# A change to a kernel

A Trainium2 kernel in raw Bass. Each change is traced through the code before it is run; then its result is given, and at the end why.

## The inputs

From the reference program:

~~~python
D_MODEL = 1024
BATCH = 1
SEQ = 256
DEPTH = 2
RET_HEADS = 4
RET_QK_DIM = 128
RET_V_DIM = 256
MLSTM_HEADS = 4
MLSTM_QK_DIM = 128
MLSTM_V_DIM = 256
CONV_WIDTH = 4
CHUNK = 128
D_FF = -(-8 * D_MODEL // (3 * 256)) * 256
ROPE_BASE = 10000.0
NORM_EPS = 1e-5
DEEPNORM_ALPHA = (2 * DEPTH) ** 0.25
DEEPNORM_BETA = (8 * DEPTH) ** -0.25
RET_QK = RET_HEADS * RET_QK_DIM
RET_V = RET_HEADS * RET_V_DIM
ML_QK = MLSTM_HEADS * MLSTM_QK_DIM
ML_V = MLSTM_HEADS * MLSTM_V_DIM
IN_SIZES = (RET_QK, RET_QK, RET_V, RET_V, 2 * ML_QK, ML_V, ML_V, MLSTM_HEADS, MLSTM_HEADS, D_MODEL, D_MODEL)
IN_BETA = (1.0, 1.0, DEEPNORM_BETA, 1.0, 1.0, DEEPNORM_BETA, 1.0, 1.0, 1.0, 1.0, 1.0)
IN_OFFSETS = tuple(int(o) for o in np.cumsum(IN_SIZES)[:-1])
D_IN = int(sum(IN_SIZES))
HEAD_DIM = 64
D_MIX = D_MODEL
N_HEADS_TOTAL = D_MIX // HEAD_DIM
N_HEADS_DIL = N_HEADS_TOTAL // 2
N_LRU_BLOCKS = N_HEADS_TOTAL // 4
N_HEADS_SB = N_HEADS_TOTAL // 4
W_DIL = N_HEADS_DIL * HEAD_DIM
def setup_inputs(seed=0):
    out = dict(first_inputs(seed))
    for name, value in second_inputs(seed + 1).items():
        if name != "x":
            out[name + "_2"] = value
    return out
def setup_inputs(seed=0):
    import zlib
    import numpy as np
    out = dict(_drawn_inputs(seed))
    spreads = {}
    factors = {'b_merge': 8.0,
     'conv_b': 8.0,
     'ret_norm_g': 8.0,
     'mlstm_norm_g': 8.0,
     'norm_gain_2': 4.582,
     'conv_b_2': 3.469,
     'gate_a_b_2': 33.561,
     'gate_x_b_2': 22.343}
    for name, (base, spread) in spreads.items():
        noise = np.random.default_rng([zlib.crc32(name.encode()), seed]).standard_normal(out[name].shape)
        drawn = base * np.exp(spread * noise) if base else spread * noise
        out[name] = __import__('jax').numpy.asarray(drawn.astype(out[name].dtype))
    for name, factor in factors.items():
        out[name] = (out[name] * factor).astype(out[name].dtype)
    return out
~~~

## The kernel

This version passes the check below. Parts that the changes do not touch are left out, as marked.

~~~python
from contextlib import ExitStack
import numpy as np
import concourse.bass as bass
from concourse import mybir
F32 = mybir.dt.float32
F32R = mybir.dt.float32r
ALU = mybir.AluOpType
ACT = mybir.ActivationFunctionType
AX = mybir.AxisListType
P = 128
S = 256
D = 1024
DEPTH = 2
H = 4
DV = 256
# ... lines 16 to 23 left out
LINE = 64
# ... lines 25 to 41 left out
def constants():
# ... lines 43 to 51 left out
    dec = np.where(rel[None] >= 0, np.exp(lg[:, None, None] * np.maximum(rel, 0)[None]), 0.0) * 128.0 ** -0.5
# ... lines 53 to 77 left out
def units_of(A):
    out = []
    def cols(w, c0, n, skew=0):
# ... lines 81 to 153 left out
def tables(units):
    at, end, half, n, h, u = {}, {}, {}, 0, 0, 0
    for l in range(DEPTH):
        for name in B1:
            at[name, l], n = n, n + 1
            u += 1 if name == "gate" else 5 if (name, l) == ("mv0", 0) else 6 if name in ("dn0", "dn1") else 2
            end[name, l] = u
            if name in ("out1", "ff0", "ff1", "dn1") or (l == 1 and name in ("mv0", "mv1")):
# ... lines 162 to 185 left out
def program(nc, A, out):
# ... lines 187 to 193 left out
    top = ExitStack()
    with top:
        def sb(name, shape, dt=F32, ctx=top):
            return ctx.enter_context(nc.sbuf_tensor(name, shape, dt))
        def sem(name):
            return top.enter_context(nc.semaphore(name))
        cst = sb("cst", [P, NCST])
        par = sb("par", [P, DEPTH, NPAR])
        pick = sb("pick", [P, 8], F32R)
        sb("gap_par", [P, 40])
        raw = [sb(f"raw{i}", [P, KU * 512]) for i in range(RAW)]
        wh = [sb(f"wh{i}", [P, KU * 512 + LINE], F32R) for i in range(RING)]
        wl = [sb(f"wl{i}", [P, KU * 512 + LINE], F32R) for i in range(RING)]
        X = sb("X", [P, 2, D])
        xh = sb("xh", [P, 8, S], F32R)
        xl = sb("xl", [P, 8, S], F32R)
        rows2 = sb("rows2", [P, D])
        small = sb("small", [P, 256])
        hb = sb("hb", [P, DEPTH, 16])
        ls = sb("ls", [P, 8, 4])
        areas = ExitStack()
        with areas:
            a1 = lambda n, s, d=F32: sb(n, s, d, areas)
            mqk = a1("mqk", [P, 8, S])
            mv = a1("mv", [P, 2, H, 258])
            a1("gap", [P, LINE - 16])
            rqT = a1("rqT", [P, H, S])
            rkT = a1("rkT", [P, H, S])
            rv = a1("rv", [P, 2, D])
            hml = a1("hml", [P, 2, D])
            hret = a1("hret", [P, 2, D])
            ga = a1("ga", [P, 8, S])
# ... lines 226 to 231 stand in the diff
            orh, orl = a2("orh", [P, 8, S]), a2("orl", [P, 8, S])
            mxh, mxl = a2("mxh", [P, 8, S]), a2("mxl", [P, 8, S])
        with ExitStack() as areas:
            a3 = lambda n, s, d=F32R: sb(n, s, d, areas)
            hdh, hdl = a3("hdh", [P, 22, S]), a3("hdl", [P, 22, S])
        with ExitStack() as areas:
            sb("pad1", [P, 14400], F32, areas)
            rows = sb("rows", [P, 2, D], F32, areas)
        with ExitStack() as areas:
            sb("pad3", [P, 14400 + 2 * S], F32, areas)
            msplit = sb("msplit", [P, S], F32R, areas)
        with ExitStack() as areas:
            a4 = lambda n, s, d=F32: sb(n, s, d, areas)
# ... lines 245 to 253 left out
            zz = a4("zz", [P, H, 384])
            tp = [a4(f"tp{i}", [P, 384]) for i in range(5)]
        with ExitStack() as areas:
            sb("pad6", [P, 14848], F32, areas)
            gw = sb("gw", [P, 4, P], F32, areas)
        with ExitStack() as areas:
            sb("pad2", [P, 4096], F32, areas)
            ee = sb("ee", [P, H, 384], F32, areas)
        with ExitStack() as areas:
            sb("pad4", [P, 4096], F32, areas)
            eel = sb("eel", [P, H, 384], F32R, areas)
            below, ones = sb("below", [P, P], F32R, areas), sb("ones", [P, P], F32R, areas)
            sb("pad5", [P, 256], F32, areas)
            eeh = sb("eeh", [P, H, 384], F32R, areas)
        ps = [top.enter_context(nc.psum_tensor(f"ps{i}", [P, 512], F32)) for i in range(8)]
        s_raw = [sem(f"s_raw{i}") for i in range(RAW)]
        s_first = [sem(f"s_first{u}") for u in range(HEAD)]
        s_hi, s_lo, s_used, s_half = sem("s_hi"), sem("s_lo"), sem("s_used"), sem("s_half")
        s_free = [sem(f"s_free{i}") for i in range(4)]
        s_fill = [sem(f"s_fill{i}") for i in range(4)]
        s_drain = [sem(f"s_drain{i}") for i in range(4)]
        s_cst, s_par, s_x, s_warm, s_gw, s_row, s_row2, s_out, s_last = (
            sem(n) for n in ("s_cst", "s_par", "s_x", "s_warm", "s_gw", "s_row", "s_row2", "s_out", "s_last"))
        s_xT = [sem(f"s_xT{q}") for q in range(3)]
        s_xh, s_xl, s_xn, s_rm = sem("s_xh"), sem("s_xl"), sem("s_xn"), sem("s_rm")
# ... lines 279 to 286 stand in the diff
            sem("s_mixed"), sem("s_mixh"), sem("s_mix"), sem("s_gate"), sem("s_ffm"), sem("s_hidh"), sem("s_hid"), sem("s_hbias"))
        s_rope, s_den, s_prob, s_silu, s_yraw, s_yh, s_y = (
            sem("s_rope"), sem("s_den"), sem("s_prob"), sem("s_silu"), sem("s_yraw"), sem("s_yh"), sem("s_y"))
        s_ln, s_tail, s_stick, s_conv2, s_lra, s_lre, s_lrv, s_lrs = (
            sem("s_ln"), sem("s_tail"), sem("s_stick"), sem("s_conv2"), sem("s_lra"), sem("s_lre"), sem("s_lrv"), sem("s_lrs"))
        def C(name, a=0, b=None, rows_=P):
            o, n = CST[name]
            return cst[0:rows_, o + a:o + (n if b is None else b)]
# ... lines 295 to 297 left out
        ident = C("ident")
# ... lines 299 to 301 left out
        tok_half = lambda t: slice(P * t, P * t + P)
        col_half = lambda c: slice(512 * c, 512 * c + 512)
        def main(name, l):
            g = AT[name, l]
            return ps[2 * (g % 2)], ps[2 * (g % 2) + 1]
# ... lines 307 to 333 left out
        negM, tri = C("negm"), C("ptri")
        dall = hret[:, :, :].rearrange("p t c -> p (t c)")
        dd_of = lambda h: dall[:, 384 * h:384 * h + 384]
# ... lines 337 to 350 left out
        early = rv[:, :, :].rearrange("p t c -> p (t c)"), hret[:, :, :].rearrange("p t c -> p (t c)")
# ... lines 352 to 356 left out
        def sync(sp):
            for u in range(NU):
# ... lines 359 to 370 left out
                if u == 7:
                    sp.dma_start(cst[:, :], A["cst"]).then_inc(s_cst, 16)
                if u == 18:
                    sp.dma_start(X[:, :, :], A["x"].rearrange("(t p) c -> p t c", p=P)).then_inc(s_x, 16)
            for t in range(2):
                for c in range(2):
# ... lines 377 to 380 left out
                    sp.dma_start(out[P * t:P * t + P, col_half(c)], xn(t)[:, col_half(c)]).then_inc(s_out, 16)
            sp.wait_ge(s_out, 64)
        def gpsimd(pool):
            def power(o, in_, n, before, v, after):
                pool.wait_ge(before, v)
                pool.tensor_tensor(o, in_, C("mhalf", 0, n), ALU.pow).then_inc(after, 1)
# ... lines 387 to 390 left out
            pool.wait_ge(s_cst, 16)
# ... lines 392 to 417 left out
        def tensor(pe):
# ... lines 419 to 424 left out
            def mm(o, a, b, start):
                return pe.matmul(o, a, b, start=start, stop=False, skip_group_check=True)
# ... lines 427 to 525 left out
            def pair(a, b, l, ready, after, third, fifth):
                unit = [take() for _ in range(3)]
                for t in range(2):
                    bank = open_bank(a, l, t)
                    half_k(t, bank, xh, xl, ready, 0, unit[0], False)
                    half_k(t, bank, xh, xl, ready, KU, unit[1], True)
                    if t == 1:
                        third()
                    half_k(t, open_bank(b, l, t), xh, xl, ready, 0, unit[2], False, after if t == 0 else None)
                last = take()
                for t in range(2):
                    half_k(t, main(b, l)[t], xh, xl, ready, KU, last, True)
                    if t == 0:
                        fifth()
            def turn_x(l, tag, t, v, src, seen, q):
                bank, fill = open_aux(f"{tag}{t}{q}", l)
                pe.wait_ge(seen, v + 2 * t + q + 1)
                for g in range(4):
                    r = pe.transpose(bank[:, tok_half(g)], src[:, P * (4 * q + g):P * (4 * q + g) + P], ident)
                r.then_inc(fill, 1)
            def gate(l):
# ... lines 547 to 549 left out
                for k in range(nk):
                    both = wh[u % RING][:, P * k:P * k + P]
                    mm(bank[:, 0:S], both, xh[:, k, :], k == 0)
                    r = mm(bank[:, 0:S], both, xl[:, k, :], False)
                r.then_inc(s_used, 1)
            def gate_turn(l):
                bank, fill = open_aux("gt", l)
                if l == 0:
                    pe.wait_ge(s_cst, 16)
                main_done("gate", l, 0)
                for t in range(2):
                    r = mm(bank[:, 8 * t:8 * t + 8], g8[:, tok_half(t)], C("fold"), t == 0)
                r.then_inc(fill, 1)
            def gate_sums(l):
                bank, fill = open_aux("gm", l)
                pe.wait_ge(s_logf, l + 1)
                for t in range(2):
                    mm(bank[:, tok_half(t)], irep[:, tok_half(t)], ident, t == 0)
                mm(bank[:, 0:S], frep[:, 0:P], tri, False)
                mm(bank[:, P:S], frep[:, P:S], tri[:, 0:P], False).then_inc(fill, 1)
                bank, fill = open_aux("gb", l)
                mm(bank[:, 0:4], tri[:, 0:P], fcol[:, 0, :], True)
                mm(bank[:, 4:8], tri[:, P:S], fcol[:, 0, :], False)
                mm(bank[:, 4:8], tri[:, 0:P], fcol[:, 1, :], False).then_inc(fill, 1)
            def gate_floor(l):
                bank = aux("gb", l)[0]
                pe.wait_ge(s_gcol, l + 1)
                for t in range(2):
                    r = mm(bank[:, 4 * t:4 * t + 4], msplit[:, tok_half(t)], pick[:, 0:4], False)
# ... lines 579 to 582 left out
            def ml_scores(l, h):
                bank, fill = open_aux(f"s{h}", l)
                pe.wait_ge(s_mqk, l + 1)
                mm(bank[:, 0:S], mqk[:, 4 + h, 0:P], mqk[:, h, :], True)
                mm(bank[:, S:S + P], mqk[:, 4 + h, P:S], mqk[:, h, P:S], False).then_inc(fill, 1)
            def ml_values(l, h, t):
                bank, fill = open_aux(f"v{h}{t}", l)
                if t == 0:
                    aux_done(f"s{h}", l)
                if h == 0 and t == 0:
                    main_done("mv1", l, 0)
# ... lines 594 to 600 stand in the diff
                if h == 0:
                    pe.wait_ge(s_rot, 4 * l + 4)
                mm(bank[:, 0:S], rkT[:, h, 0:P], rqT[:, h, :], True)
                mm(bank[:, S:S + P], rkT[:, h, P:S], rqT[:, h, P:S], False).then_inc(fill, 1)
            def ret_values(l, h):
                bank, fill = open_aux(f"rp{h}", l)
# ... lines 607 to 616 stand in the diff
                if kp == 0:
                    pe.wait_ge(s_gated, seen)
                for k2 in range(2):
                    for t in range(2):
                        k = 2 * kp + k2
                        r = pe.transpose(bank[:, S * k2 + P * t:S * k2 + P * t + P], src[:, t, tok_half(k)], ident)
                r.then_inc(fill, 1)
# ... lines 624 to 641 left out
            def hidden_turn(l, j, t):
                bank, fill = open_aux(f"f{j}{t}", l)
                main_done(f"ff{j}", l, t)
                for k in range(2):
                    r = pe.transpose(bank[:, tok_half(k)], tmp[2 + t][:, tok_half(k)], ident)
# ... lines 647 to 654 left out
            nothing = lambda: None
            pe.wait_ge(s_warm, 1)
            for n in range(5):
                mm(ps[7][:, 0:S], gb[:, 0, 0:P], gb[:, 0, :], n == 0)
            for l in range(DEPTH):
                xw = x_whole(2 * l)
                one = lambda name, lh, ll, ready, mode, nu=2: group(SIDE1, steps, name, l, nu, lh, ll, ready, mode)
                if l == 0:
                    one("mv0", xh, xl, xw, "tok", 5)
                    one("mv1", xh, xl, xw, "tok")
                else:
                    pair("mv0", "mv1", l, x_part(2), lambda q: turn_x(0, "xb", 1, 4, X[:, 1, :], s_xn, q), nothing, nothing)
                gate(l)
                one("mqk0", xh, xl, xw, "col")
                one("mqk1", xh, xl, xw, "col")
                for name in ("rv0", "rv1"):
# ... lines 671 to 681 left out
                pair("ff0", "ff1", l, x_part(2 * l + 1), lambda q: turn_x(l, "xa", 1, 8 * l, X[:, 1, :], s_xn, q),
# ... lines 683 to 698 left out
            def dil_scores(l, pr):
# ... lines 700 to 702 left out
                for hh in range(2):
# ... lines 704 to 706 left out
                    mm(bank[:, P:P + S], q_[:, P:S], k_[:, :], False).then_inc(fill, 1)
# ... lines 708 to 725 left out
            def stick_scores(l, g):
                for h in (2 * g, 2 * g + 1):
# ... lines 728 to 734 left out
                    mm(bank[:, S:S + P], k_[:, P:S], q_[:, P:S], False).then_inc(fill, 1)
# ... lines 736 to 828 left out
            for l in range(DEPTH):
                tag, at = ("xb", 1) if l == 0 else ("2x", 0)
                one = lambda name, mode: group(SIDE2, steps2, name, l, 2, xh, xl, x_whole(4 + l), mode)
                pair("q", "k", l, x_part(4 + l), lambda q: turn_x(at, tag, 1, 4 * l, xn(1), s_rm, q), nothing, nothing)
# ... lines 833 to 837 left out
                project(l, nothing if l == DEPTH - 1 else lambda: [turn_x(0, "2x", 0, 4, xn(0), s_rm, q) for q in range(2)])
            assert use == NU
        def scalar(act):
# ... lines 841 to 846 left out
            def highs(upto):
                nonlocal high
                while high < min(upto, NU):
# ... lines 850 to 854 left out
                    if units[u][1] == 8:
                        hi, _, src = gate_columns_of(u)
                        act.activation(hi, src, ACT.Copy).then_inc(s_hi, 1)
                    else:
                        act.activation(stretch(wh, u, 0, m), source(u)[:, 0:m], ACT.Copy).then_inc(s_hi, 1)
# ... lines 860 to 863 left out
            def own(r):
                nonlocal count
                count += 1
                r.then_inc(s_act, 1)
                act.wait_ge(s_act, count)
            def main_full(name, l, t=1):
                act.wait_ge(*done(name, l, t))
            def freed_by(name, l, t):
                return freed(name, l, t)[0]
# ... lines 873 to 884 left out
            def split_x(tag, l, t, v):
                for q in range(2):
                    bank, fill, drained, n = aux(f"{tag}{t}{q}", l)
                    act.wait_ge(fill, n + 1)
                    act.activation(xh[:, 4 * q:4 * q + 4, tok_half(t)], bank[:, :].rearrange("p (k t) -> p k t", k=4), ACT.Copy).then_inc(s_xh, 1)
            def nle():
                act.preload_act_table_set("natural_log_exp_and_others")
            def exp_set():
# ... lines 893 to 900 stand in the diff
            def floor_of_max(l):
                act.wait_ge(s_gbias, l + 1)
                bank, _, drained, _ = aux("gb", l)
                act.activation(gcol[:, 1, :, :], bank[:, 0:8].rearrange("p (t h) -> p t h", t=2), ACT.Exp).then_inc(drained, 1)
            def decay(l, h):
                _, _, drained, n = aux(f"d{h}", l)
                act.wait_ge(drained, n + 1)
                act.activation(dd_of(h), dd_of(h), ACT.Exp).then_inc(s_dec, 1)
            def conv_bias(l, i, j):
                if j == 0:
                    name, o0 = f"mqk{i}", PAR["convw"][0] + 16 * i
                    main_full(name, l)
                    banks = main(name, l)
# ... lines 914 to 916 left out
                    r.then_inc(s_conv, 1)
            def silu_qk(l):
                act.preload_act_table_set("silu_and_others")
                free, v = freed("mqk1", l, 1)
                act.wait_ge(free, v + 1)
                act.activation(mqk[:, :, :], mqk[:, :, :], ACT.Silu).then_inc(s_mqk, 1)
            def ml_values(l, h, t):
                bank, _, drained, _ = aux(f"v{h}{t}", l)
                k = 2 * h + t
                act.wait_ge(s_vstat, 8 * l + k + 1)
                act.activation(small[:, 160 + k:161 + k], bank[:, 256:257], ACT.Abs)
                act.activation(hml[:, t, DV * h:DV * h + DV], bank[:, 0:256], ACT.Copy).then_inc(drained, 1)
# ... lines 929 to 935 stand in the diff
                    bank = main("r" + which, l)[b]
                    if which == "k":
                        act.wait_ge(s_rot, 4 * l + b + 1)
                    act.activation(tmp[3 + b][0:64, :], bank[64:P, :], ACT.Copy)
                    act.activation(tmp[3 + b][64:P, :], bank[0:64, :], ACT.Copy).then_inc(s_swap, 1)
            def ret_values(l, h):
                bank, _, drained, _ = aux(f"rp{h}", l)
                act.wait_ge(s_rstat, 4 * l + h + 1)
                act.activation(hret[:, :, DV * h:DV * h + DV], bank[:, :].rearrange("p (t d) -> p t d", t=2), ACT.Copy).then_inc(drained, 1)
            def merge_gate(l, dst, name, b0, o0):
                main_full(name, l)
                banks = main(name, l)
                if l == 0:
                    act.wait_ge(s_hbias, 1)
                for j in range(4):
                    r = act.activation(dst[:, b0 + j, :], banks[j // 2][:, S * (j % 2):S * (j % 2) + S], ACT.Tanh,
                                       bias=hb[:, l, o0 + b0 + j:o0 + b0 + j + 1], scale=0.5)
                    if j % 2 == 1:
                        r.then_inc(freed_by(name, l, j // 2), 1)
            def out_gate(l, i):
                name = ("rg0", "rg1", "mo0", "mo1")[i]
                main_full(name, l)
                for t in range(2):
                    if i:
                        act.wait_ge(s_gated, 8 * l + 2 * (i - 1) + t + 1)
                    bank, free = main(name, l)[t], freed_by(name, l, t)
                    if i < 2:
                        act.activation(tmp[t][:, :], bank[:, :], ACT.Silu).then_inc(free, 1)
                    else:
                        act.activation(tmp[t][:, :], bank[:, :], ACT.Tanh, scale=0.5).then_inc(free, 1)
            def spread(l, tag, kp, dst, gain):
                bank, fill, _, n = aux(f"{tag}{kp}", l)
                act.wait_ge(fill, n + 1)
                for k2 in range(2):
                    k = 2 * kp + k2
                    r = act.activation(dst[:, k, :], bank[:, S * k2:S * k2 + S], ACT.Copy, scale=R(gain, l, k, k + 1))
                r.then_inc(s_sph, 1)
            def mix_high(l, c):
                act.wait_ge(s_mixed, 2 * l + c + 1)
                act.activation(mxh[:, 4 * c:4 * c + 4, :], ga[:, 4 * c:4 * c + 4, :], ACT.Copy).then_inc(s_mixh, 1)
            def first_ff(l, j, t):
# ... lines 977 to 980 left out
                act.activation(tmp[t][:, 0:256], main(f"ff{j}", l)[t][:, 0:256], ACT.Silu).then_inc(s_gate, 1)
            def hidden_turn(l, j, t):
                bank, fill, drained, n = aux(f"f{j}{t}", l)
                act.wait_ge(fill, n + 1)
                act.activation(hdh[:, 2 * j:2 * j + 2, tok_half(t)], bank[:, 0:256].rearrange("p (k t) -> p k t", k=2), ACT.Copy).then_inc(s_hidh, 1)
            def hidden(l, j):
                name = f"ff{j}"
                main_full(name, l)
                a_, b_ = tmp[(2 * j) % 4], tmp[(2 * j + 1) % 4]
                if j >= 4:
                    act.wait_ge(s_hid, 9 * l + j - 3)
                act.activation(a_[:, :], main(name, l)[0][:, :], ACT.Silu).then_inc(freed_by(name, l, 0), 1)
                free, v = freed(name, l, 1)
                act.wait_ge(free, v + 1)
                act.activation(hdh[:, 2 * j:2 * j + 2, :].rearrange("p k t -> p (k t)"), b_[:, :], ACT.Copy).then_inc(s_hidh, 1)
            def squares(t, ready, value, rest):
                act.wait_ge(ready, value)
                act.activation(rest, X[:, t, 0:512], ACT.Square, scale=D ** -0.5, accum_out=st6[:, t, 0, 0:1]).then_inc(s_sq, 1)
# ... lines 999 to 1010 left out
            def pair(ev_a, ev_b, l, after, third, fifth):
                take(3)
                highs(use - 3 + RING)
                ev_a(0)
                after()
                ev_a(1)
                highs(use - 1 + RING)
                third()
                take()
                highs(use - 1 + RING)
                ev_b(0)
                fifth()
                ev_b(1)
            nle()
            for q, (k0, n) in enumerate(FIRST):
                act.wait_ge(s_xT[q], 16)
                act.activation(xh[:, k0:k0 + n, :], xT[:, k0:k0 + n, :], ACT.Copy).then_inc(s_xh, (1, 1, 2)[q])
# ... lines 1028 to 1034 left out
            nothing = lambda: None
# ... lines 1036 to 1074 left out
            def copy_q(l, t):
                main_full("q", l, t)
                act.activation(qk2[:, t, 0:8, :], main("q", l)[t][:, :].rearrange("p (h d) -> p h d", h=8), ACT.Copy,
                               scale=-0.125).then_inc(freed_by("q", l, t), 1)
            def copy_k(l, t):
                main_full("k", l, t)
                act.activation(qk2[:, t, 8:16, :], main("k", l)[t][:, :].rearrange("p (h d) -> p h d", h=8), ACT.Copy).then_inc(freed_by("k", l, t), 1)
            def rope_turn(l, c):
                for t in range(2):
                    bank, fill, drained, n = aux(f"2r{c}{t}", l)
                    act.wait_ge(fill, n + 1)
                    act.activation(qkT[:, 4 * c:4 * c + 4, tok_half(t)], bank[:, :].rearrange("p (g c) -> p g c", g=4), ACT.Copy).then_inc(drained, 1)
# ... lines 1087 to 1095 left out
            def dil_turn(l, pr):
                for hh in range(2):
                    bank, fill, drained, n = aux(f"2T{2 * pr + hh}", l)
                    act.wait_ge(fill, n + 1)
                    act.activation(probT[hh], bank[:, 0:384], ACT.Copy).then_inc(drained, 1)
            def y_high(k):
                act.activation(yh[:, k, :], sg2[:, k, :], ACT.Copy).then_inc(s_yh, 1)
# ... lines 1103 to 1106 left out
            def copy_av(l):
                main_full("av", l)
                for t in range(2):
                    act.activation(av[:, t, :], main("av", l)[t][:, :], ACT.Copy).then_inc(freed_by("av", l, t), 1)
# ... lines 1111 to 1116 left out
            def copy_cqk(l):
                main_full("cqk", l)
                for b in range(2):
                    act.activation(cqk[:, 2 * b:2 * b + 2, :].rearrange("p k t -> p (k t)"), main("cqk", l)[b][:, :], ACT.Copy).then_inc(
# ... lines 1121 to 1128 left out
            def stick_log(l):
                nle()
                for g in range(2):
                    act.activation(fe[g], fe[g], ACT.Ln, bias=C("ptri", 255, 256)).then_inc(s_ln, 1)
# ... lines 1133 to 1174 left out
            def stick_gate(l):
                main_full("cvg", l)
                bv, bg = main("cvg", l)
                act.activation(cv[:, :, :], bv[:, :].rearrange("p (t c) -> p t c", t=2), ACT.Copy).then_inc(freed_by("cvg", l, 0), 1)
# ... lines 1179 to 1182 left out
            for l in range(DEPTH):
# ... lines 1184 to 1203 left out
                for t in range(2):
# ... lines 1205 to 1210 left out
                    if end_of_all(l, t):
                        act.wait_ge(s_last, 1)
                        act.wait_ge(s_rms, 6)
                        act.activation(xn(t)[:, 0:512], xn(t)[:, 0:512], ACT.Copy, scale=rsd[:, t:t + 1]).then_inc(s_last, 1)
        def vector(dve):
# ... lines 1216 to 1222 left out
            def lows(upto):
                nonlocal low
                while low < min(upto, limit, NU):
# ... lines 1226 to 1229 left out
                    if n == 8:
                        hi, lo, src = gate_columns_of(u)
                        dve.tensor_tensor(lo, src, f32(hi), ALU.subtract).then_inc(s_lo, 2)
                    else:
                        dve.tensor_tensor(stretch(wl, u, a, nk * n), source(u)[:, a:nk * n], f32(stretch(wh, u, a, nk * n)),
                                          ALU.subtract).then_inc(s_lo, 1 if a else 2)
                    low += 1
            def first_half_low():
                nonlocal halved, limit
                u = low
                if u < high:
# ... lines 1241 to 1243 left out
                    dve.tensor_tensor(stretch(wl, u, 0, m), source(u)[:, 0:m], f32(stretch(wh, u, 0, m)), ALU.subtract).then_inc(s_lo, 1)
# ... lines 1245 to 1253 left out
            def own(r):
                nonlocal count
                count += 1
                r.then_inc(s_vec, 1)
                return count
            def after(n):
                dve.wait_ge(s_vec, n)
            def main_full(name, l, t=1):
                dve.wait_ge(*done(name, l, t))
            def freed_by(name, l, t):
                return freed(name, l, t)[0]
# ... lines 1265 to 1285 left out
            def log_series(f, e_, z, z2, s_, v, part):
                if part == 0:
                    dve.wait_ge(s_exp, v)
                    after(own(dve.tensor_scalar(z, e_, 2.0, None, ALU.add)))
# ... lines 1290 to 1292 left out
                    after(own(dve.tensor_scalar(s_, z2, 2.0 / 15, 2.0 / 13, ALU.mult, ALU.add)))
                for n in (11, 9) if part == 0 else (7, 5, 3):
                    after(own(dve.tensor_tensor(s_, s_, z2, ALU.mult)))
                    after(own(dve.tensor_scalar(s_, s_, 2.0 / n, None, ALU.add)))
                if part == 1:
                    after(own(dve.tensor_tensor(s_, s_, z2, ALU.mult)))
                    after(own(dve.tensor_scalar(s_, s_, 2.0, None, ALU.add)))
                    after(own(dve.tensor_tensor(s_, s_, z, ALU.mult)))
                    after(own(dve.scalar_tensor_tensor(out=f, in0=f, scalar=0.0, in1=s_, op0=ALU.min, op1=ALU.subtract)))
            def split_x(tag, l, t, v):
                for q in range(2):
                    bank, drained = aux_full(f"{tag}{t}{q}", l)
                    dve.wait_ge(s_xh, 4 * v + 2 * t + q + 1)
                    hi, lo = xh[:, 4 * q:4 * q + 4, tok_half(t)], xl[:, 4 * q:4 * q + 4, tok_half(t)]
                    dve.tensor_tensor(lo, bank[:, :].rearrange("p (k t) -> p k t", k=4), f32(hi), ALU.subtract).then_inc(drained, 1)
# ... lines 1308 to 1317 left out
            def running_max(l):
                bank, drained = aux_full("gm", l)
                after(own(dve.tensor_tensor_scan(mrow, bank[:, 0:S], C("negm"), 0.0, ALU.max, ALU.max)))
                after(own(dve.tensor_copy(msplit[:, :], mrow)))
                dve.tensor_tensor(msplit[64:P, :], mrow[64:P], f32(msplit[64:P, :]), ALU.subtract).then_inc(drained, 1)
                if l == 0:
                    own(dve.tensor_copy(pick[:, 0:4], C("pick")))
                bank, _ = aux_full("gb", l)
                dve.tensor_tensor(gcol[:, 0, :, :], icol, bank[:, 0:8].rearrange("p (t h) -> p t h", t=2), ALU.add).then_inc(s_gcol, 1)
            def decay(l, h):
                bank, drained = aux_full(f"d{h}", l)
                dve.wait_ge(s_gcol, l + 1)
                dd = dd_of(h)
                dve.scalar_tensor_tensor(out=dd[:, 0:S], in0=bank[:, 0:S], scalar=gcol[:, 0, 0, h:h + 1], in1=negM, op0=ALU.add, op1=ALU.min)
                dve.scalar_tensor_tensor(out=dd[:, S:S + P], in0=bank[:, P:S], scalar=gcol[:, 0, 1, h:h + 1], in1=negM[:, 0:P],
                                         op0=ALU.add, op1=ALU.min).then_inc(drained, 1)
            def conv_tap(l, i, j):
# ... lines 1335 to 1337 left out
                if j == 1:
                    dve.wait_ge(s_conv, 2 * l + i + 1)
                else:
                    after(count)
                for m in range(4):
                    o, x_ = mqk[:, 4 * i + m, s:S], main(name, l)[m // 2][:, S * (m % 2):S * (m % 2) + S - s]
                    r = dve.scalar_tensor_tensor(out=o, in0=x_, scalar=par[:, l, o0 + 4 * m + tap:o0 + 4 * m + tap + 1], in1=o,
                                                 op0=ALU.mult, op1=ALU.add)
                    if j == 3 and m % 2 == 1:
# ... lines 1347 to 1357 stand in the diff
                dve.bn_stats(small[:, 96 + 6 * k:102 + 6 * k], bank[:, 0:256]).then_inc(s_vstat, 1)
            def ml_variance(l):
                dve.wait_ge(s_vstat, 8 * l + 8)
                for k in range(8):
                    r = dve.bn_aggr(mva[:, k, :], small[:, 96 + 6 * k:102 + 6 * k])
                own(r)
                _, _, drained, n = aux("v31", l)
# ... lines 1365 to 1370 left out
                dve.tensor_scalar(mstd, mstd, LN_EPS, None, ALU.add).then_inc(s_mvar, 1)
            def ml_normal(l):
                dve.wait_ge(s_mstd, l + 1)
                after(own(dve.scalar_tensor_tensor(out=mstd, in0=mstd, scalar=0.5, in1=den8, op0=ALU.mult, op1=ALU.mult)))
                after(own(dve.scalar_tensor_tensor(out=mneg, in0=mva[:, :, 0], scalar=-1.0, in1=mstd, op0=ALU.mult, op1=ALU.mult)))
                for k in range(8):
                    o = hml[:, k % 2, DV * (k // 2):DV * (k // 2) + DV]
                    r = dve.tensor_scalar(o, o, mstd[:, k:k + 1], mneg[:, k:k + 1], ALU.mult, ALU.add)
                own(r)
            def rotate(l, which):
                name, dst = "r" + which, rqT if which == "q" else rkT
                cos, sin = (C(n).unsqueeze(1).broadcast_to([P, 2, S]) for n in ("cosr", "sinr"))
                for b in range(2):
                    o, other = dst[:, 2 * b:2 * b + 2, :], tmp[3 + b][:, :].rearrange("p (h t) -> p h t", h=2)
                    dve.wait_ge(s_swap, 4 * l + 2 * (which == "k") + b + 1)
                    dve.tensor_tensor(o, main(name, l)[b][:, :].rearrange("p (h t) -> p h t", h=2), cos, ALU.mult).then_inc(freed_by(name, l, b), 1)
                    after(own(dve.tensor_tensor(other, other, sin, ALU.mult)))
                    main_done(name, l, b)
# ... lines 1389 to 1397 stand in the diff
                    k = 2 * h + t
                    r = dve.bn_stats(small[:, 184 + 6 * k:190 + 6 * k], bank[:, DV * t:DV * t + DV])
                r.then_inc(s_rstat, 1)
            def ret_variance(l):
                dve.wait_ge(s_rstat, 4 * l + 4)
                for k in range(8):
                    r = dve.bn_aggr(rva[:, k, :], small[:, 184 + 6 * k:190 + 6 * k])
                after(own(r))
                dve.tensor_scalar(rstd8, rva[:, :, 1], LN_EPS, None, ALU.add).then_inc(s_rvar, 1)
            def ret_normal(l):
# ... lines 1408 to 1411 left out
                for k in range(8):
                    o = hret[:, k % 2, DV * (k // 2):DV * (k // 2) + DV]
                    r = dve.tensor_scalar(o, o, rstd8[:, k:k + 1], rneg[:, k:k + 1], ALU.mult, ALU.add)
                own(r)
            def out_gate(l, i):
                name = ("rg0", "rg1", "mo0", "mo1")[i]
                for t in range(2):
# ... lines 1419 to 1421 left out
                    o = (hret if i < 2 else hml)[:, t, col_half(i % 2)]
                    if i < 2:
                        dve.tensor_tensor(o, o, tmp[t][:, :], ALU.mult).then_inc(s_gated, 1)
                    else:
                        dve.scalar_tensor_tensor(out=o, in0=tmp[t][:, :], scalar=1.0, in1=o, op0=ALU.add, op1=ALU.mult).then_inc(s_gated, 1)
            def spread(l, tag, kp, hi, lo, gain, v):
                bank, drained = aux_full(f"{tag}{kp}", l)
                dve.wait_ge(s_sph, v)
                for k2 in range(2):
                    k = 2 * kp + k2
                    r = dve.scalar_tensor_tensor(out=lo[:, k, :], in0=bank[:, S * k2:S * k2 + S], scalar=R(gain, l, k, k + 1),
                                                 in1=f32(hi)[:, k, :], op0=ALU.mult, op1=ALU.subtract)
                r.then_inc(drained, 1)
            def merge(l, name, dst, c):
                main_full(name, l)
                for b in range(2):
                    o = dst[:, 4 * c + 2 * b:4 * c + 2 * b + 2, :].rearrange("p k t -> p (k t)")
                    dve.scalar_tensor_tensor(out=o, in0=o, scalar=1.0, in1=main(name, l)[b][:, :], op0=ALU.add,
                                             op1=ALU.mult).then_inc(freed_by(name, l, b), 1)
                if dst is gb:
# ... lines 1442 to 1444 left out
                    dve.tensor_tensor(o, o, o2, ALU.add).then_inc(s_mixed, 1)
                    dve.wait_ge(s_mixh, 2 * l + c + 1)
                    dve.tensor_tensor(mxl[:, 4 * c:4 * c + 4, :], o, f32(mxh[:, 4 * c:4 * c + 4, :]), ALU.subtract).then_inc(s_mix, 1)
            def residual(l, name, t, c, a):
                main_full(name, l, t)
                o = X[:, t, col_half(c)]
                dve.scalar_tensor_tensor(out=o, in0=o, scalar=a, in1=main(name, l)[t][:, :], op0=ALU.mult, op1=ALU.add).then_inc(
                    freed_by(name, l, t), 1)
# ... lines 1453 to 1462 left out
            def square_sum(x_, start_, sum_):
                return dve.tensor_tensor_reduce(x_[0], x_[1], x_[1], 1.0 / D, start_, ALU.mult, ALU.add, sum_)
            def mean_square(t, n, x_ready):
# ... lines 1466 to 1468 left out
                dve.tensor_tensor(rsd[:, t:t + 1], st6[:, t, 0, 0:1], rsd[:, t:t + 1], ALU.add).then_inc(s_ms, 1)
# ... lines 1470 to 1494 left out
            def normal(l, name, t, a, eps, n):
# ... lines 1496 to 1499 left out
                dve.tensor_scalar(rsd[:, t:t + 1], mv2[:, t, 1:2], eps, None, ALU.add).then_inc(s_var, 1)
# ... lines 1501 to 1505 left out
                for c in range(2):
                    after(count - 1 + c)
                    o = X[:, t, col_half(c)]
                    dve.scalar_tensor_tensor(out=o, in0=o, scalar=rsd[:, t:t + 1], in1=rows[:, 1, col_half(c)], op0=ALU.mult,
                                             op1=ALU.add).then_inc(s_xn, 1)
                if n == 4:
                    mean_square(t, t + 1, lambda: dve.wait_ge(s_xn, 12 + 2 * t + 2))
            def first_ff(l, j, t):
# ... lines 1514 to 1517 left out
                dve.tensor_tensor(tmp[2 + t][:, 0:256], tmp[t][:, 0:256], main(name, l)[t][:, 256:512], ALU.mult).then_inc(freed_by(name, l, t), 1)
            def hidden_turn(l, j, t):
                bank, drained = aux_full(f"f{j}{t}", l)
                dve.wait_ge(s_hidh, 13 * l + 2 * j + t + 1)
                hi, lo = hdh[:, 2 * j:2 * j + 2, tok_half(t)], hdl[:, 2 * j:2 * j + 2, tok_half(t)]
                dve.tensor_tensor(lo, bank[:, 0:256].rearrange("p (k t) -> p k t", k=2), f32(hi), ALU.subtract).then_inc(drained, 1)
            def hidden(l, j):
# ... lines 1525 to 1528 left out
                dve.tensor_tensor(b_[:, :], a_[:, :], main(name, l)[1][:, :], ALU.mult).then_inc(freed_by(name, l, 1), 1)
                dve.wait_ge(s_hidh, 13 * l + j + 3)
                flat2 = lambda a: a[:, 2 * j:2 * j + 2, :].rearrange("p k t -> p (k t)")
                dve.tensor_tensor(flat2(hdl), b_[:, :], f32(flat2(hdh)), ALU.subtract).then_inc(s_hid, 1)
# ... lines 1533 to 1558 left out
            def pair(ev_a, ev_b, l, turn, third, fifth):
                for i in range(3):
                    take()
                    lows(high)
                    highs(use - 1 - i + RING)
                ev_a(0)
                lows(high)
                turn()
                lift()
                lows(high)
                ev_a(1)
                lows(high)
                highs(use - 1 + RING)
                third()
                lows(high)
                take()
                lows(high)
                highs(use - 1 + RING)
                ev_b(0)
                fifth()
                lows(high)
                ev_b(1)
                lows(high)
# ... lines 1582 to 1593 left out
            for q, (k0, n) in enumerate(FIRST):
                dve.wait_ge(s_xh, (1, 2, 4)[q])
                dve.tensor_tensor(xl[:, k0:k0 + n, :], xT[:, k0:k0 + n, :], f32(xh[:, k0:k0 + n, :]), ALU.subtract).then_inc(s_xl, (1, 1, 2)[q])
                raise_high((2, 3, 4)[q])
                lows((2, 3, 4)[q])
            steps = {
                "gt": gate_columns, "lam": lambda_log, "ls1": lambda l: log_series(f8, *w8, l + 2, 0), "ls2": forget_log, "scan": running_max, "d": decay,
                "conv": conv_tap, "s": ml_scores, "v": ml_values, "hm1": ml_variance, "hm2": ml_normal,
                "rs": ret_scores, "rp": ret_values, "rn1": ret_variance, "rn2": ret_normal,
                "or": lambda l, kp: spread(l, "or", kp, orh, orl, "retg", 8 * l + kp + 1),
                "om": lambda l, kp: spread(l, "om", kp, omh, oml, "mlg", 8 * l + kp + 5), "f": hidden_turn,
            }
# ... lines 1606 to 1625 stand in the diff
                    one(name)
                for i, name in enumerate(("rg0", "rg1", "mo0", "mo1")):
                    one(name, lambda: out_gate(l, i))
                for c in range(2):
                    one(f"yr{c}", lambda: merge(l, f"yr{c}", ga, c))
                for c in range(2):
                    one(f"ym{c}", lambda: merge(l, f"ym{c}", gb, c))
                one("out0", lambda: first_columns(l, "out0", 2 * ALPHA))
                by_half("out1", l, 0, 2, lambda t: normal(l, "out1", t, 2 * ALPHA, 4 * LN_EPS, 2 * l + 1), lambda: split_x("xa", l, 0, 2 * l + 1))
                pair(lambda t: first_ff(l, 0, t), lambda t: first_ff(l, 1, t), l, lambda: split_x("xa", l, 1, 2 * l + 1),
# ... lines 1636 to 1639 left out
                by_half("dn1", l, 4 - l, 2 + l, lambda t: normal(l, "dn1", t, ALPHA, LN_EPS, 2 * l + 2), lambda: split_x("xb", l, 0, 2 * l + 2))
            def rope(l):
                main_done("k", l, 1)
                x1, x2 = qk2[:, :, :, 0:8], qk2[:, :, :, 8:16]
                c_ = C("c2").rearrange("p (t c) -> p t c", t=2).unsqueeze(2).broadcast_to([P, 2, 16, 8])
                s_ = C("s2").rearrange("p (t c) -> p t c", t=2).unsqueeze(2).broadcast_to([P, 2, 16, 8])
# ... lines 1646 to 1650 left out
                dve.tensor_tensor(x1, q4[0], q4[1], ALU.subtract)
                dve.tensor_tensor(x2, q4[2], q4[3], ALU.add).then_inc(s_rope, 1)
            def dil_scores(l, pr):
                for h in (2 * pr, 2 * pr + 1):
                    bank, drained = aux_full(f"2S{h}", l)
                    for t, (a, z) in enumerate(spans):
                        r = dve.tensor_tensor_reduce(tp[h % 4][:, a:z], bank[:, a:z], C("lnc", a, z), 1.0, 3.0e38, ALU.add, ALU.min,
# ... lines 1658 to 1666 left out
            def y_out(l, k, src, raised):
# ... lines 1668 to 1670 left out
                dve.tensor_tensor(yl[:, k, :], v, f32(yh[:, k, :]), ALU.subtract).then_inc(s_y, 1)
# ... lines 1672 to 1674 left out
            def silu_end(l, name, b, k, n):
                dve.wait_ge(s_silu, 4 * l + n)
                v = sg2[:, k:k + 2, :].rearrange("p k t -> p (k t)")
                dve.scalar_tensor_tensor(out=v, in0=v, scalar=1.0, in1=main(name, l)[b][:, :], op0=ALU.add, op1=ALU.mult).then_inc(
                    freed_by(name, l, b), 1)
# ... lines 1680 to 1683 left out
            def stick_scores(l, g):
                for h in (2 * g, 2 * g + 1):
                    bank, drained = aux_full(f"2c{h}", l)
                    dve.scalar_tensor_tensor(out=zz[:, h, :], in0=bank[:, 0:384], scalar=0.125, in1=C("negs"), op0=ALU.mult,
                                             op1=ALU.add).then_inc(drained, 1)
            def stick_tail(l, g):
                dve.wait_ge(s_ln, 2 * l + g + 1)
                hi, lo = ([a[:, 2 * g:2 * g + 2, :].rearrange("p h c -> p (h c)") for a in (eeh, eel)])
# ... lines 1692 to 1696 left out
                dve.tensor_tensor(lo, fe[g], f32(hi), ALU.subtract).then_inc(s_tail, 1)
            def stick_sums(l, g):
                for h in (2 * g, 2 * g + 1):
                    bank, drained = aux_full(f"2k{h}", l)
                    dve.tensor_tensor(zz[:, h, :], zz[:, h, :], bank[:, 0:384], ALU.subtract).then_inc(drained, 1)
# ... lines 1702 to 1704 left out
            def lru_in(l):
# ... lines 1706 to 1714 left out
                r.then_inc(freed_by("b", l, 0), 1)
# ... lines 1716 to 1830 left out
~~~

## The check

Each version is built for the chip and then run in the instruction-level simulator with its race detector on. The run must end, and the outputs must be finite and agree with the reference within bounds. A version can fail by a data race, a semaphore race, a deadlock, NaN or inf, wrong values, a read of memory that it has not written, or a refusal by the build. The simulator fills memory that was never written with NaN and refuses most reads of bytes that still belong to an earlier tile.

## Change 1, to the kernel above

~~~diff
--- before.py
+++ after.py
@@ -226,6 +226,20 @@
             gb = a1("gb", [P, 8, S])
             tmp = [a1(f"tmp{i}", [P, 512]) for i in range(5)]
         with ExitStack() as areas:
+            sb("pad7", [P, 2048], F32, areas)
+            mvh = sb("mvh", [P, 2, H, 258], F32R, areas)
+            sb("pad8", [P, LINE - 16], F32, areas)
+            ddh = sb("ddh", [P, H, 512], F32R, areas)
+            rvh = sb("rvh", [P, 2, D], F32R, areas)
+            sb("pad9", [P, 2048], F32, areas)
+            ddl = sb("ddl", [P, H, 384], F32R, areas)
+            sb("pad10", [P, 512], F32, areas)
+            mvl = sb("mvl", [P, 2, H, DV], F32R, areas)
+            rvl = sb("rvl", [P, 2, D], F32R, areas)
+            rdh = [sb(f"rdh{i}", [P, 512], F32R, areas) for i in range(2)]
+            sb("pad11", [P, 512], F32, areas)
+            rdl = [sb(f"rdl{i}", [P, 512], F32R, areas) for i in range(2)]
+        with ExitStack() as areas:
             a2 = lambda n, s, d=F32R: sb(n, s, d, areas)
             omh, oml = a2("omh", [P, 8, S]), a2("oml", [P, 8, S])
             a2("pad", [P, LINE])
@@ -279,8 +293,8 @@
         s_var, s_rstd, s_sq, s_ms, s_rms = sem("s_var"), sem("s_rstd"), sem("s_sq"), sem("s_ms"), sem("s_rms")
         s_vec, s_act = sem("s_vec"), sem("s_act")
         s_abs, s_exp, s_logf, s_gcol, s_gbias = sem("s_abs"), sem("s_exp"), sem("s_logf"), sem("s_gcol"), sem("s_gbias")
-        s_dec, s_conv, s_mqk, s_vstat, s_mvar, s_mstd = (
-            sem("s_dec"), sem("s_conv"), sem("s_mqk"), sem("s_vstat"), sem("s_mvar"), sem("s_mstd"))
+        s_mvh, s_rvh, s_dec, s_conv, s_mqk, s_vstat, s_mvar, s_mstd = (
+            sem("s_mvh"), sem("s_rvh"), sem("s_dec"), sem("s_conv"), sem("s_mqk"), sem("s_vstat"), sem("s_mvar"), sem("s_mstd"))
         s_swap, s_rot, s_rstat, s_rvar, s_rsd, s_gated, s_sph = (
             sem("s_swap"), sem("s_rot"), sem("s_rstat"), sem("s_rvar"), sem("s_rsd"), sem("s_gated"), sem("s_sph"))
         s_mixed, s_mixh, s_mix, s_gate, s_ffm, s_hidh, s_hid, s_hbias = (
@@ -594,7 +608,9 @@
                     main_done("mv1", l, 1)
                 for s in range(t + 1):
                     o = P * t if s == 0 else S
-                    r = pe.matmul(bank[:, 0:257], dd_of(h)[:, o:o + P], mv[:, s, h, 0:257], start=(s == 0), stop=(s == t))
+                    mm(bank[:, 0:258], ddh[:, h, o:o + P], mvh[:, s, h, :], s == 0)
+                    mm(bank[:, 0:258], ddl[:, h, o:o + P], mvh[:, s, h, :], False)
+                    r = mm(bank[:, 0:DV], ddh[:, h, o:o + P], mvl[:, s, h, :], False)
                 r.then_inc(fill, 1)
             def ret_scores(l, h):
                 bank, fill = open_aux(f"rs{h}", l)
@@ -607,10 +623,14 @@
                 aux_done(f"rs{h}", l)
                 if h == 0:
                     main_done("rv1", l, 1)
+                hi, lo, cols = rdh[h % 2], rdl[h % 2], slice(DV * h, DV * h + DV)
                 for t in range(2):
                     for s in range(t + 1):
                         o = P * t if s == 0 else S
-                        r = mm(bank[:, DV * t:DV * t + DV], tmp[3 + h % 2][:, o:o + P], rv[:, s, DV * h:DV * h + DV], t == 0)
+                        out_ = bank[:, DV * t:DV * t + DV]
+                        mm(out_, hi[:, o:o + P], rvh[:, s, cols], t == 0)
+                        mm(out_, lo[:, o:o + P], rvh[:, s, cols], False)
+                        r = mm(out_, hi[:, o:o + P], rvl[:, s, cols], False)
                 r.then_inc(fill, 1)
             def turn_gated(l, tag, kp, src, seen):
                 bank, fill = open_aux(f"{tag}{kp}", l)
@@ -893,8 +913,8 @@
                 act.preload_act_table_set("exp_and_others")
             def copy_mv(l, t, c):
                 main_full(f"mv{c}", l, t)
-                act.activation(mv[:, t, 2 * c:2 * c + 2, 0:256], main(f"mv{c}", l)[t][:, :].rearrange("p (h d) -> p h d", h=2),
-                               ACT.Copy).then_inc(freed_by(f"mv{c}", l, t), 1)
+                act.activation(mvh[:, t, 2 * c:2 * c + 2, 0:DV], main(f"mv{c}", l)[t][:, :].rearrange("p (h d) -> p h d", h=2),
+                               ACT.Copy).then_inc(s_mvh, 1)
             def exp_of_abs(v):
                 act.wait_ge(s_abs, v)
                 act.activation(ls[:, 1, :] if v == 1 else small[:, 96:104], ls[:, 1, :] if v == 1 else small[:, 96:104], ACT.Exp).then_inc(s_exp, 1)
@@ -929,7 +949,7 @@
             def copy_rv(l, c):
                 main_full(f"rv{c}", l)
                 for t in range(2):
-                    act.activation(rv[:, t, col_half(c)], main(f"rv{c}", l)[t][:, :], ACT.Copy).then_inc(freed_by(f"rv{c}", l, t), 1)
+                    act.activation(rvh[:, t, col_half(c)], main(f"rv{c}", l)[t][:, :], ACT.Copy).then_inc(s_rvh, 1)
             def swap(l, which):
                 main_full("r" + which, l)
                 for b in range(2):
@@ -1347,11 +1367,23 @@
                         r.then_inc(freed_by(name, l, m // 2), 1)
                 if j < 3:
                     own(r)
+            def mv_low(l, t, c):
+                dve.wait_ge(s_mvh, 4 * l + 2 * c + t + 1)
+                cols = slice(2 * c, 2 * c + 2)
+                dve.tensor_tensor(mvl[:, t, cols, :], main(f"mv{c}", l)[t][:, :].rearrange("p (h d) -> p h d", h=2),
+                                  f32(mvh[:, t, cols, 0:DV]), ALU.subtract).then_inc(freed_by(f"mv{c}", l, t), 1)
+            def rv_low(l, c):
+                for t in range(2):
+                    dve.wait_ge(s_rvh, 4 * l + 2 * c + t + 1)
+                    dve.tensor_tensor(rvl[:, t, col_half(c)], main(f"rv{c}", l)[t][:, :], f32(rvh[:, t, col_half(c)]),
+                                      ALU.subtract).then_inc(freed_by(f"rv{c}", l, t), 1)
             def ml_scores(l, h):
                 bank, drained = aux_full(f"s{h}", l)
                 dve.wait_ge(s_dec, 4 * l + h + 1)
-                dve.scalar_tensor_tensor(out=dd_of(h), in0=bank[:, 0:384], scalar=128.0 ** -0.5, in1=dd_of(h), op0=ALU.mult,
-                                         op1=ALU.mult).then_inc(drained, 1)
+                dd, hi = dd_of(h), ddh[:, h, 0:384]
+                after(own(dve.scalar_tensor_tensor(out=dd, in0=bank[:, 0:384], scalar=128.0 ** -0.5, in1=dd, op0=ALU.mult, op1=ALU.mult)))
+                after(own(dve.tensor_copy(hi, dd)))
+                dve.tensor_tensor(ddl[:, h, :], dd, f32(hi), ALU.subtract).then_inc(drained, 1)
             def ml_values(l, h, t):
                 bank, _ = aux_full(f"v{h}{t}", l)
                 k = 2 * h + t
@@ -1389,9 +1421,11 @@
                     dve.tensor_tensor(o, o, other, ALU.add).then_inc(s_rot, 1)
             def ret_scores(l, h):
                 bank, drained = aux_full(f"rs{h}", l)
-                dd, dec = tmp[3 + h % 2], C("dec", S * h, S * h + S)
+                dd, dec, hi = tmp[3 + h % 2][:, 0:384], C("dec", S * h, S * h + S), rdh[h % 2][:, 0:384]
                 dve.tensor_tensor(dd[:, 0:S], bank[:, 0:S], dec, ALU.mult)
-                dve.tensor_tensor(dd[:, S:S + P], bank[:, S:S + P], dec[:, 0:P], ALU.mult).then_inc(drained, 1)
+                after(own(dve.tensor_tensor(dd[:, S:S + P], bank[:, S:S + P], dec[:, 0:P], ALU.mult)))
+                after(own(dve.tensor_copy(hi, dd)))
+                dve.tensor_tensor(rdl[h % 2][:, 0:384], dd, f32(hi), ALU.subtract).then_inc(drained, 1)
             def ret_values(l, h):
                 bank, _ = aux_full(f"rp{h}", l)
                 for t in range(2):
@@ -1606,20 +1640,22 @@
             nothing = lambda *_: None
             for l in range(DEPTH):
                 one = lambda name, evac=None, nu=2: group(SIDE1, name, l, nu, evac)
-                dve.memset(mv[:, :, :, 256:258], 1.0)
+                dve.memset(mvh[:, :, :, 256:258], 1.0)
                 if l == 0:
-                    one("mv0", None, 5)
-                    one("mv1")
+                    one("mv0", lambda: [mv_low(l, t, 0) for t in range(2)], 5)
+                    one("mv1", lambda: [mv_low(l, t, 1) for t in range(2)])
                     before_layers()
                 else:
-                    pair(nothing, nothing, l, lambda: split_x("xb", 0, 1, 2), nothing, nothing)
+                    pair(lambda t: mv_low(l, t, 0), lambda t: mv_low(l, t, 1), l, lambda: split_x("xb", 0, 1, 2), nothing, nothing)
                 take()
                 lows(high)
                 highs(use - 1 + RING)
                 main_full("gate", l)
                 dve.tensor_scalar(g8, main("gate", l)[0][:, 0:S], R("bif", l), None, ALU.add).then_inc(freed_by("gate", l, 0), 1)
-                for name in ("mqk0", "mqk1", "rv0", "rv1"):
+                for name in ("mqk0", "mqk1"):
                     one(name)
+                for c in range(2):
+                    one(f"rv{c}", lambda: rv_low(l, c))
                 one("rq", lambda: rotate(l, "q"))
                 one("rk", lambda: rotate(l, "k"))
                 for name in ("ga0", "ga1", "gb0", "gb1"):
~~~

### Trace

1. The diff, in its order.
 - Areas: one more overlaid area with mvh, ddh, rvh, ddl, mvl, rvl, rdh, rdl and pads 7 to 11.
 - Semaphores: s_mvh and s_rvh added.
 - PE `ml_values`: one matmul becomes three, on 258, 258 and 256 columns. PE `ret_values`: the same split, on rdh/rdl and rvh/rvl.
 - ACT `copy_mv`, `copy_rv`: write mvh/rvh and increment s_mvh/s_rvh instead of freeing the bank.
 - DVE: new `mv_low`, `rv_low`, which free the banks. `ml_scores` and `ret_scores` split into high and low.
 - DVE main loop: memset on mvh, and evacuations passed for mv0, mv1, rv0, rv1.

2. Addresses, in fp32 per partition from the area base.
 - Old area: mqk 0, mv 2048, gap 4112, rqT 4160, rkT 5184, rv 6208, hml 8256, hret 10304, ga 12352, gb 14400, tmp0 16448, tmp1 16960, tmp2 17472, tmp3 17984, tmp4 18496, end 19008.
 - New area: mvh 2048, ddh 4160 to 6208, rvh 6208, ddl 10304 to 11840, mvl 12352 to 14400, rvl 14400 to 16448, rdh 16448 and 16960, rdl 17984 and 18496, end 19008.
 - The ends are equal, so no space is added. The overlays are mvh on mv, ddh on rqT and rkT, rvh on rv, ddl on `dd_of`, mvl on ga, rvl on gb, rdh on tmp0/tmp1, and rdl on tmp3/tmp4.

3. Does the in-place low part damage its source? `ddl[:, h, :]` starts at 10304 + 384h, and `dd_of(h)` at the same place. The instruction reads dd and writes the same element. The high copy is already complete, through `after(own(dve.tensor_copy(hi, dd)))`. Both are 4-byte elements, so there is no shift between read and write. rdl against tmp3/tmp4 is the same over 384 columns. The Trainium skill (VectorE: DVE Perf Modes) says that a same-engine read after write needs a semaphore, and each new dependent pair has one. In `ret_scores` the first half product has no increment of its own, but the wait is on the second product, which follows it on a strict FIFO engine. This closes.

4. PE `ml_values`, t = 0: s = 0, o = 0, the first product starts and clears the bank's bits, and the next two accumulate. t = 1: s = 0 uses o = 128, s = 1 uses o = 256, with start only at s = 0. The third product covers columns 0 to 255. Column 256 receives (ddh + ddl) times 1, which is the row sum that ACT reads at `bank[:, 256:257]`. Column 257 is unused, but mvh column 257 is written by the memset. 258 fp32 fit a bank.

5. PE `ret_values`: t = 0 starts once. t = 1 has start False on columns 256 to 511, whose bits the first start cleared, so its first product overwrites and the rest add. By the Trainium skill (PSUM) this is the disjoint-column idiom. The missing lo*lo product is second order. No wrong value follows.

6. The mv handshake. ACT waits `main_full(f"mv{c}", l, t)`, copies and increments s_mvh. DVE waits 4l + 2c + t + 1. Layer 0 gives 1, 2, 3, 4 and layer 1 gives 5, 6, 7, 8. DVE reads the bank after the ACT read has completed, so the two readers do not meet in one bank. DVE then increments the bank's free semaphore once, where ACT did so before, so the counts are kept. PE's `main_done("mv1", l, 0)` and `main_done("mv1", l, 1)` now follow both the high and the low writes. mv0's low parts precede mv1's on DVE. The memset precedes all of them.

7. The rv handshake: s_rvh goes to 4 in layer 0 and 8 in layer 1, in the order c, t on both sides. `ret_values` waits `main_done("rv1", l, 1)`. The lambdas over c are passed to `one` in the same way as `lambda: merge(l, f"yr{c}", ga, c)`.

8. Can DVE now wait in a circle at layer 1? DVE `pair` runs `ev_a(0)`, which waits for ACT's t = 0 copy, then `turn()`. PE finishes mv0's t = 0 products with the first halves of x before it needs the second ones, and ACT's `pair` runs `ev_a(0)` before `after()`. No cycle forms on those lines.

9. Double buffering of rdh: `rdh[h % 2]` has the same period as `tmp[3 + h % 2]`, and the same products on PE read both. The rewrite at h = 2 comes under the ordering that guards tmp3 at h = 2.

10. Is ddh read before `rotate` writes rqT? rqT is written when rq is evacuated. The reads of ddh end with v31. The order of side steps against groups is in `SIDE1`, which is left out. One bound is printed: mqk1 (g = 4) and rv1 (g = 6) share banks 0 and 1, so conv ends before rv1's products start. The s and v steps can then run beside rv1 and rq. No printed line places v31 later than rq.

11. Is mvl dead before `merge_gate` writes ga? That write follows ga0, which is two groups after rq. Is rvl dead before gb is written at gb0? The rs/rp steps can run beside ga0 and ga1 once `s_rot` reaches 4l + 4. Is rdh dead before tmp0 is written at rg0? rg0 follows gb1. Each of these again depends on `SIDE1`.

12. msplit sits at 14400 + 512 = 14912 to 15168. rv1's t = 0 low part, `rvl[:, 0, 512:1024]`, covers 14912 to 15424 and so overlaps it; rv0's parts, 14400 to 14912 and 15424 to 15936, do not. msplit is read by `gate_floor`, and any further reader on PE is in the lines left out after it. `decay` results are needed by `ml_scores` through s_dec, so the gate chain comes early, probably before rv1 is evacuated. The step table lists d ahead of conv, and conv ends before rv1's products start. That does not settle the order. The homes of g8, irep, frep and mrow are left out too.

13. Reuse across layers: mvl and rvl in layer 1 cover ga and gb/rows. rows is read by DVE in `normal`, whose `s_xn` increments PE waits for in `turn_x` before the rv products; ACT's copy waits for those products, and `rv_low` waits for ACT through s_rvh. The warm-up products on gb come before rv0's products on PE, and DVE `rv_low` follows those. mvh, ddh and rvh cover hdh/hdl, which PE read in dn1 before mv0 of layer 1. These close.

14. Operand rules: the new copies and subtractions write F32R tensors, as xh/xl do. The F32R products have both operands F32R and even widths of 258 and 256. The new form is `dve.memset(mvh[:, :, :, 256:258], 1.0)` on an F32R tensor, while `pick` is made by a copy. The Trainium skill does not say whether a memset may write that dtype. 1.0 needs no rounding, so its value is exact.

15. Weighing: the arithmetic, counts, bank handovers and in-place splits hold. The riskiest access is rvl over msplit in gb, closed only in part by conv ending before rv1's bank reuse. Next are ddh under rqT and the F32R memset. No printed line shows a fault, so the version is expected to pass, with a race on an overlay as the main alternative.

Verdict before the run: it passes the check (chance of passing: 60 in 100).

### Result

The version was refused by the build.

~~~text
AssertionError: memset: ap has dtype dt.float32r, which MEMSET cannot write (the compiler back end fails NEFF generation with NCC_IXCG864, an ISA check); memset a float32 bitcast of the access pattern instead, ap.bitcast(dt.float32), which fills it with the constant's float32 bits (a float32r matmul truncates the low 12 mantissa bits of whatever the tile holds)
  line 1864, in kernel: program(nc, aps, out)
  line 1821, in program: block.vector(vector)
  line 1643, in vector: dve.memset(mvh[:, :, :, 256:258], 1.0)
~~~

## Trying a fix

Step 14 came upon this fault and left it open: it named `dve.memset(mvh[:, :, :, 256:258], 1.0)` as a new form on an F32R tensor. The message settles it: MEMSET cannot write dt.float32r, raised from line 1643 in vector. The repair can fill the same bytes through a float32 view; 1.0 has no low mantissa bits to lose.

~~~diff
--- before.py
+++ after.py
@@ -1641,5 +1641,5 @@
             for l in range(DEPTH):
                 one = lambda name, evac=None, nu=2: group(SIDE1, name, l, nu, evac)
-                dve.memset(mvh[:, :, :, 256:258], 1.0)
+                dve.memset(mvh[:, :, :, 256:258].bitcast(F32), 1.0)
                 if l == 0:
                     one("mv0", lambda: [mv_low(l, t, 0) for t in range(2)], 5)
~~~

The view keeps address, shape and element size, so the build should accept the memset and columns 256 and 257 of mvh still hold 1.0. No count or space changes. The refusal came before any run, so the overlays of steps 10 to 13 are untested: ddh under rqT, rvl over msplit, and the memset of layer 1 over hdh. A check that float32r operands were written as float32r could also object. These keep the chance moderate. Chance of passing: 62 in 100.

The patched version passed the check.

The run confirms that the build accepts the float32 view and that the race detector stays quiet on this version; the patched version was not run on a chip. The patch cures the fault for the check: the fill keeps its place, bytes and value. It adds no order and gives up no part of the change. The printed lines show no other memset to mend. The overlays that the forecast called untested ran in this version without a report.

## Why change 1 failed

The rule that decides the case comes from the message: MEMSET is refused by the dtype of its output access pattern, whatever the constant. Before the change the fill went to `mv`, which `a1` makes with its default `F32`, so the same call was legal. The change declared the new home `F32R`.

On a chip. The build refuses this version, so no program exists and nothing reaches a chip.

The trace in hindsight. Step 14 asked the right question, whether a memset may write that dtype, and then left it with the remark that 1.0 needs no rounding. That remark concerns the value, while the refusal concerns the output type. Step 15 ranked the F32R memset behind two overlay doubts. Its sentence that no printed line shows a fault is false: `dve.memset(mvh[:, :, :, 256:258], 1.0)` stands in the diff and is the refused call.

The printed code gave a signal. Every other printed write to an `F32R` tile is an activation, a `tensor_copy`, a `tensor_tensor` or, in DVE `spread`, a `scalar_tensor_tensor`. The memset was the one form without such a precedent, and the build meets it on every schedule, before any race can show.

The overlay doubts of steps 10 to 12 concern placements that the patched version keeps, and it passed with the race detector on. The address sums in step 2, the overlap in step 12 and the counts in steps 6 and 7 recount correctly.

To carry over. When a change fills a float32r tile with a constant, check that the fill instruction may write that dtype: MEMSET may not, while a memset of the tile's float32 bitcast builds and fills the same bytes. By the message, a float32r matmul then truncates the low 12 mantissa bits of what the tile holds, from which 1.0 loses nothing.
